# A change to a kernel

A Trainium2 kernel in raw Bass. Each change is traced through the code before it is run; then its result is given, and at the end why.

## The inputs

From the reference program:

~~~python
D_MODEL = 1024
BATCH = 1
SEQ = 512
DEPTH = 1
CHUNK = 64
MEM_LEN = 256
EPS = 1e-6
NEG = -1e30
FOX_HEAD_DIM = 64
D_FOX = 3 * D_MODEL // 4
FOX_HEADS = D_FOX // FOX_HEAD_DIM
Q_BLOCK = 128
D_S5 = 3 * D_MODEL // 4
S5_GROUP = 16
S5_GROUPS = D_S5 // S5_GROUP
S5_STATE = 64
D_MEM = D_MODEL // 2
MEM_HEADS = 4
MEM_HEAD_DIM = D_MEM // MEM_HEADS
N_BRANCH = 3
IN_SIZES = (D_FOX, D_FOX, D_FOX, FOX_HEADS, D_FOX,
            D_S5, D_S5,
            D_MEM, D_MEM,
            N_BRANCH * D_MODEL)
N_IN = sum(IN_SIZES)
DEPTH_2 = 2
HEAD_DIM = 64
A_Q_HEADS = 8
A_KV_HEADS = 2
B_GROUPS = ((128, 1), (512, 4), (2048, 16))
B_HEADS = 4
N_B = len(B_GROUPS)
D_FF = 4 * D_MODEL
GRID_W = 64
ROPE_THETA = 10000.0
A_Q_W = A_Q_HEADS * HEAD_DIM
A_KV_W = A_KV_HEADS * HEAD_DIM
B_W = B_HEADS * HEAD_DIM
IN_SIZES_2 = [A_Q_W, A_KV_W, A_KV_W] + [B_W] * (3 * N_B) + [D_MODEL, D_MODEL]
IN_W = sum(IN_SIZES_2)
IN_SPLITS = [int(v) for v in np.cumsum(IN_SIZES_2)[:-1]]
def setup_inputs(seed=0):
    out = dict(first_inputs(seed))
    for name, value in second_inputs(seed + 1).items():
        if name != "x":
            out[name + "_2"] = value
    return out
def setup_inputs(seed=0):
    import zlib
    import numpy as np
    out = dict(_drawn_inputs(seed))
    spreads = {}
    factors = {'g_norm': 8.0,
     'g_mem_norm': 8.0,
     'g_final': 2.84,
     'b_merge': 8.0,
     'lam_re': 64.0,
     'lam_im': 64.0,
     'log_step': 64.0,
     's5_b_re': 64.0,
     's5_b_im': 64.0,
     's5_c_re': 64.0,
     's5_c_im': 64.0,
     'b_glu': 8.0,
     'g_mix_2': 5.105,
     'q_norm_a_2': 8.0,
     'k_norm_a_2': 8.0,
     'q_norm_b_2': 8.0,
     'k_norm_b_2': 8.0}
    for name, (base, spread) in spreads.items():
        noise = np.random.default_rng([zlib.crc32(name.encode()), seed]).standard_normal(out[name].shape)
        drawn = base * np.exp(spread * noise) if base else spread * noise
        out[name] = __import__('jax').numpy.asarray(drawn.astype(out[name].dtype))
    for name, factor in factors.items():
        out[name] = (out[name] * factor).astype(out[name].dtype)
    return out
~~~

## The kernel

This version passes the check below. Parts that the changes do not touch are left out, as marked.

~~~python
import itertools
import math
import numpy as np
import concourse.bass as bass
from concourse import mybir
F32 = mybir.dt.float32
F32R = mybir.dt.float32r
I32 = mybir.dt.int32
ALU = mybir.AluOpType
ACT = mybir.ActivationFunctionType
AX_X = mybir.AxisListType.X
P = 128
# ... lines 13 to 15 left out
KD = D // P
# ... lines 17 to 45 left out
        self.sem = sem
        self.total = 0
class Stage:
    def __init__(self, K, entry, tensor_entry):
        self.K = K
# ... lines 51 to 73 left out
class Kit:
    def __init__(self, nc):
# ... lines 76 to 78 left out
        self.done = {}
# ... lines 80 to 90 left out
    def sig(self, name):
        if name not in self.signals:
            self.signals[name] = Signal(self.nc.alloc_semaphore(name))
        return self.signals[name]
# ... lines 95 to 134 left out
    def weight_used(self, key, sem, value):
        if key[1] is None:
            self.done[key[0]] = (sem, value)
# ... lines 138 to 140 left out
def load_weights(K, sp):
    for i, (src, _, _, _) in enumerate(K.slabs):
        for turn in K.sync_turns.get(i, ()):
            turn(sp)
        if i >= SLOTS:
# ... lines 146 to 148 left out
            else:
                sp.wait_ge(*K.done[j])
# ... lines 151 to 163 left out
def split_weights(K, pool):
# ... lines 165 to 183 left out
    for j in range(2, len(K.half_at)):
# ... lines 185 to 196 left out
        if i == K.first["f"] and c == 1:
# ... lines 198 to 205 left out
def plan_slabs(K, T):
    halves = 0
    landed = [0] * SLOTS
    K.first = {}
    def add(name, w, rows, col0, cols, split=True, part=None, pairs=False, width=SLAB_W, below=None):
        nonlocal halves
        for c in range(0, cols, width):
# ... lines 213 to 228 left out
            K.first.setdefault(name, len(K.slabs))
# ... lines 230 to 236 left out
    K.ada_after = {}
    K.ada_order = []
    K.ada_slab = {}
    n_ada = [0, 0]
    def ada(l, half=1):
# ... lines 242 to 247 left out
        K.ada_after[key] = len(K.slabs)
        K.ada_slab[len(K.slabs)] = (l, i)
        K.ada_order.append((l, i))
        K.done[len(K.slabs)] = (K.sig("ada_scaled").sem, l * 24 + i + 1)
# ... lines 252 to 285 left out
    for l in range(LAYERS):
# ... lines 287 to 299 left out
        for what, kg in FF_ORDER:
            for c in range(4):
                if what == 1:
                    add(f"ff1{l}{kg}{c}", T["w_ff1_2"][l], dm, 0, FF, part=4 * kg + c)
# ... lines 304 to 309 left out
    K.half_at = {h: key for key, h in K.position.items()}
# ... lines 311 to 318 left out
        ins = K.nc.scalar.activation(w[:, k, :], w[:, k, :], ACT.Copy, scale=K.c_act[:, k:k + 1])
# ... lines 320 to 336 left out
        ins = K.nc.tensor.transpose(K.ps[:, bank, at:at + P], K.ada_acc[:, n % 2, c * P:(c + 1) * P], K.ident)
# ... lines 338 to 347 left out
def tiles_stage(K, tiles, banks, act=None, dve=None, act_on=None, after=None, entry=None, arriving=None, tensor_entry=None, act_lead=4,
                also=None, ahead=None, ada_bank=7, late=None, entry_at=None, waits=None, ada_lead=2, ada_lag=3, back=None, done=0):
    nc, ps = K.nc, K.ps
    made, taken, between = (K.sig(s) for s in ("tile_made", "tile_taken", "act_to_dve"))
    m0, t0, b0 = made.total, taken.total, between.total
    after = after or {}
    N = len(tiles)
    final = {}
    for n, t in enumerate(tiles):
        for m in t:
            if m[5] is not None:
                final[m[5]] = n
                K.weight_used(m[5], made.sem, m0 + n + 1)
# ... lines 361 to 371 left out
    bufs = (ada_bank if ada else 8) // banks
# ... lines 373 to 378 left out
    with K.stage(entry, arriving[2] if arriving else tensor_entry) as block:
        @block.tensor
        def _(pe):
# ... lines 382 to 392 left out
            first = 0
            if arriving is not None:
                first = 2 + done
                size = len(tiles[0])
                per = 1 if tiles[0][0][5][1] is None else 3
                for j in range(0, size, per):
                    pe.wait_ge(arriving[0].sem, arriving[1] + max(j // per + 1, arriving[3]))
                    for n in range(done, done + 2):
                        for x in range(j, j + per):
                            ins = product(n, x)
                        if j + per == size:
                            ins.then_inc(made.sem, 1)
            for n, t in enumerate(tiles):
                if n < first:
# ... lines 407 to 412 left out
                if n in after:
                    pe.wait_ge(taken.sem, t0 + after[n] + 1)
# ... lines 415 to 418 left out
                ins.then_inc(made.sem, 1)
                for s in ada.get(n - ada_lag, []):
                    ada_sum(K, pe, s, ada_bank)
                if back is not None and n - 1 >= back.first:
                    back.turn(pe, n - 1, t0)
            if late is None:
                for s in rest:
                    ada_sum(K, pe, s, ada_bank)
            if back is not None:
                back.turn(pe, N - 1, t0)
        if act is None and (ada or also is not None):
            @block.scalar
            def _(e):
                for n in range(N):
                    for s in ada.get(n, []):
                        ada_scale(K, e, s)
                    if also is not None:
                        also(e, n)
        if act is not None:
            @block.scalar
            def _(e):
                j = 0
                for n in range(N):
                    if not both or n in on:
                        e.wait_ge(made.sem, m0 + n + 1)
# ... lines 444 to 449 left out
                    if also is not None:
                        also(e, n)
                    if back is not None and n >= back.first:
                        back.copy(e, n)
        if dve is not None:
            @block.vector
            def _(e):
                for n in range(N):
                    if ahead is not None:
                        ahead(e, n)
                    early = ada.get(n, []) if n == 0 and arriving is not None else []
                    for s in early:
                        ada_add(K, e, s)
                    e.wait_ge(made.sem, m0 + n + 1)
# ... lines 464 to 466 left out
                    for s in ada.get(n - ada_lag, []):
                        ada_take(K, e, s, ada_bank)
# ... lines 469 to 471 left out
                if late is None:
                    for s in rest:
                        ada_take(K, e, s, ada_bank)
    made.total += N
# ... lines 476 to 478 left out
        K.close(scalar=between)
    n_ada = sum(len(x) for x in ada.values())
    K.sig("ada_taken").total += n_ada
    K.close(tensor=made, vector=taken)
    if n_ada:
        K.close(ada=K.sig("ada_taken"))
class TurnBack:
    def __init__(self, K, first, banks):
        self.K, self.first, self.banks = K, first, banks
        self.turned, self.copied = K.sig("out_turned"), K.sig("out_copied")
        K.xo = K.region("xo", [P, TT, D], 0)
    def turn(self, pe, n, t0):
        K, m = self.K, n - self.first
# ... lines 492 to 497 left out
    def copy(self, e, n):
        K, m = self.K, n - self.first
# ... lines 500 to 502 left out
class Stream:
    def __init__(self, K, tiles, banks, take, arriving=None, also=None):
        self.K, self.tiles, self.banks, self.take_one = K, tiles, banks, take
        self.arriving, self.also = arriving, also
        self.made, self.taken = K.sig("stream_made"), K.sig("stream_taken")
        self.m0, self.t0 = self.made.total, self.taken.total
# ... lines 509 to 511 left out
        for n, t in enumerate(tiles):
            for m in t:
                K.weight_used(m[5], self.made.sem, self.m0 + n + 1)
        self.made.total += len(tiles)
# ... lines 516 to 518 left out
    def feed(self, pe, upto):
        K = self.K
        while self.fed < upto:
            n = self.whole(self.fed)
            j = self.fed - (self.ends[n - 1] if n else 0)
            if self.arriving is not None and n < 2:
                k, x = divmod(self.fed, 6)
                n, j = x // 3, 3 * k + x % 3
                if x == 0:
# ... lines 528 to 533 left out
                    pe.wait_ge(self.arriving[0].sem, self.arriving[1] + k + 1)
# ... lines 535 to 539 left out
            if key not in self.seen and (self.arriving is None or n >= 2):
# ... lines 541 to 544 left out
            if stop:
                ins.then_inc(self.made.sem, 1)
            self.fed += 1
    def take(self, e, upto):
        while self.took < self.whole(upto):
            n = self.took
            e.wait_ge(self.made.sem, self.m0 + n + 1)
            self.take_one(e, n, self.K.ps[:, self.banks[n], :]).then_inc(self.taken.sem, 1)
            self.took += 1
            if self.also is not None:
                self.also(e, n)
def products(bank, rows, cols, pairs, key):
    return [(bank, rows, cols, a, b, key, i == 0, i == len(pairs) - 1) for i, (a, b) in enumerate(pairs)]
def column_tiles(K, slab0, n_tiles, kt, rhs, n=SEQ, bank=0):
    out = []
    for m in range(n_tiles):
        s = slab0
        for _ in range(m // 2):
            s = K.next_slab(s)
        c = (m % 2) * P
        if K.slabs[s][3]:
            hi, lo = K.half(s, m % 2)
            rh, rl = rhs
            pairs = [p for k in range(kt) for p in ((hi[:, k, :], rh[:, k, 0:n]), (hi[:, k, :], rl[:, k, 0:n]),
                                                    (lo[:, k, :], rh[:, k, 0:n]))]
            out.append(products(bank, P, (0, n), pairs, (s, m % 2)))
        else:
            w = K.slot(s)
            out.append(products(bank, P, (0, n), [(w[:, k, c:c + P], rhs[:, k, 0:n]) for k in range(kt)], (s, None)))
    return out
# ... lines 575 to 587 left out
    ins = K.nc.vector.tensor_tensor(sq, x, x, ALU.mult)
# ... lines 589 to 596 left out
class Unnormed:
    def __init__(self, K, src, gain):
        self.K, self.src, self.gain = K, src, gain
# ... lines 600 to 603 left out
    def round_up(self, e, k):
        K = self.K
        K.nc.scalar.activation(K.hT[0][:, k, :], self.src[:, k, :], ACT.Copy, scale=self.gain[:, k:k + 1]
                               ).then_inc(self.high.sem, 1)
    def low_part(self, e, k):
        K = self.K
        e.wait_ge(self.high.sem, self.base + k + 1)
        K.nc.vector.scalar_tensor_tensor(K.hT[1][:, k, :], self.src[:, k, :], self.gain[:, k:k + 1],
                                         K.hT[0][:, k, :].bitcast(F32), ALU.mult, ALU.subtract).then_inc(self.low.sem, 1)
def norm_stage(K, src, gain, dst, shift, sums, last, unnormed, tiles, places, made, take, twice=None):
    nc, v, ps = K.nc, K.nc.vector, K.ps
    tile_banks, turn_bank, root_bank, shift_bank, other_bank, chunk_banks = places
    K.rms_count += 1
    c = K.rms_count
    outer_rstd = K.region(f"outer_rstd{c}", [P, SEQ], 53248)
    rstd = K.region(f"rstd{c}", [P, SEQ], 55296)
    if chunk_banks is None:
        in_sbuf = K.region(f"normed{c}", [P, 2, SEQ], 57344)
        tmp = [in_sbuf[:, k, :] for k in range(2)]
    else:
        tmp = [ps[:, k, :] for k in chunk_banks]
    nar = K.narrow
    turned, root, inverted, spread, copied, scaled, high, low, used = (K.sig(s) for s in (
        "sums_turned", "root_ready", "root_inverted", "rstd_spread", "rstd_copied", "norm_scaled", "norm_high",
        "norm_low", "unnormed_used"))
    t0, o0, i0, w0, c0, s0, h0, l0, u0 = (g.total for g in (turned, root, inverted, spread, copied, scaled, high, low, used))
    taken, outer = K.sig("tile_taken"), K.sig("outer_normed")
    made0 = made.total
    if twice is None:
        with K.stage({}) as block:
            @block.scalar
            def _(e):
                nc.scalar.activation(nar[:, 6, 0:1], K.eps[:, 0:1], ACT.Sqrt)
    with K.stage(tensor_entry={}) as block:
        @block.tensor
        def _(pe):
            def products_of(k):
                pe.wait_ge(unnormed.low.sem, unnormed.base + k + 1)
                for n, t in enumerate(tiles):
                    if k == 0:
                        K.weight_here(pe, t[0][5])
                    for x in range(3 * k, 3 * k + 3):
                        _, rows, cols, lhsT, rhs, _, start, stop = t[x]
                        ins = nc.tensor.matmul(ps[0:rows, tile_banks[n], cols[0]:cols[1]], lhsT, rhs, start=start, stop=stop)
                ins.then_inc(used.sem, 1)
            def shift_of(n, k):
                for x in (3 * k, 3 * k + 2):
                    ins = nc.tensor.matmul(ps[:, shift_bank, 2 * n:2 * n + 2], tiles[n][x][3], K.shift_two[:, k, :],
                                           start=x == 0, stop=x == 3 * KD - 1)
                if k == KD - 1:
                    ins.then_inc(made.sem, 1)
            def turn(bank, parts):
                for t in range(TT):
                    for n, x in enumerate(parts):
                        ins = nc.tensor.matmul(ps[:, bank, t:t + 1], x[:, t * P:(t + 1) * P], K.ones[:, 0:1],
                                               start=n == 0, stop=n == len(parts) - 1)
                ins.then_inc(turned.sem, 1)
            def spread_root(bank, row):
                for t in range(TT):
                    ins = nc.tensor.transpose(ps[:, bank, t * P:(t + 1) * P], nar[:, row, t:t + 1].broadcast_to([P, P]),
                                              K.ident)
                ins.then_inc(spread.sem, 1)
            pe.wait_ge(taken.sem, taken.total - 2)
            for k in range(KD):
                products_of(k)
                if twice is not None:
                    squared, summed = twice[0]
                    for h in (2 * k, 2 * k + 1):
                        shift_of(h // KD, h % KD)
                    if k == 1:
                        pe.wait_ge(taken.sem, taken.total)
                        pe.wait_ge(summed.sem, summed.total)
                        pe.wait_ge(squared.sem, squared.total - 1)
                        turn(turn_bank, (sums, last))
                    if k == 3:
                        pe.wait_ge(inverted.sem, i0 + 1)
                        spread_root(root_bank, 4)
                    if k == 4:
                        pe.wait_ge(squared.sem, squared.total)
                        turn(other_bank, (twice[3], twice[4]))
                    if k == 6:
# ... lines 685 to 695 stand in the diff
                pe.wait_ge(copied.sem, c0 + 1)
        @block.scalar
        def _(e):
            unnormed.round_up(e, KD - 1)
            e.wait_ge(turned.sem, t0 + 1)
            if twice is not None:
                nc.scalar.activation(nar[:, 3, :], ps[:, turn_bank, 0:TT], ACT.Sqrt, bias=K.eps_squared, scale=1.0 / D
                                     ).then_inc(root.sem, 1)
                e.wait_ge(turned.sem, t0 + 2)
                nc.scalar.activation(nar[:, 0, :], ps[:, other_bank, 0:TT], ACT.Sqrt, bias=K.eps[:, 0:1], scale=1.0 / D
                                     ).then_inc(root.sem, 1)
            else:
                nc.scalar.activation(nar[:, 3, :], ps[:, turn_bank, 0:TT], ACT.Sqrt, bias=K.eps[:, 0:1], scale=1.0 / D
                                     ).then_inc(root.sem, 1)
            def round_up(k):
                e.wait_ge(scaled.sem, s0 + k + 1)
                e.wait_ge(used.sem, u0 + k + 1)
                nc.scalar.activation(dst[0][:, k, :], tmp[k % 2], ACT.Identity, bias=shift[:, k:k + 1]
                                     ).then_inc(high.sem, 1)
            for k in range(KD):
                round_up(k)
                if k == 1 and twice is not None:
                    e.wait_ge(spread.sem, w0 + 2)
                    nc.scalar.activation(outer_rstd[:, :], ps[:, other_bank, :], ACT.Copy).then_inc(copied.sem, 1)
        @block.vector
        def _(e):
            unnormed.low_part(e, KD - 1)
            e.wait_ge(root.sem, o0 + 1)
            v.reciprocal(nar[:, 4, :], nar[:, 3, :]).then_inc(inverted.sem, 1)
            def low_part(k):
                e.wait_ge(high.sem, h0 + k + 1)
                v.scalar_tensor_tensor(dst[1][:, k, :], tmp[k % 2], shift[:, k:k + 1], dst[0][:, k, :].bitcast(F32),
                                       ALU.add, ALU.subtract).then_inc(low.sem, 1)
            e.wait_ge(spread.sem, w0 + 1)
            for k in range(KD):
                if k >= 2:
                    e.wait_ge(low.sem, l0 + k - 1)
                v.scalar_tensor_tensor(tmp[k % 2], src[:, k, :], gain[:, k:k + 1],
                                       ps[:, root_bank, :], ALU.mult, ALU.mult).then_inc(scaled.sem, 1)
                if k == 0 and twice is not None:
                    e.wait_ge(root.sem, o0 + 2)
                    v.reciprocal(nar[:, 1, :], nar[:, 0, :]).then_inc(inverted.sem, 1)
# ... lines 738 to 741 left out
            e.wait_ge(made.sem, made0 + len(tiles))
            for n in range(len(tiles)):
                K.link(e, "dve_step", v.tensor_reduce(K.shift_of[:, n:n + 1], ps[:, shift_bank, 2 * n:2 * n + 2], AX_X, ALU.add))
# ... lines 745 to 761 left out
    K.close(tensor=spread)
    before = dict(K.last)
    K.close(scalar=high, vector=low)
    if twice is not None:
        outer.total += 1
        K.close(vector=outer)
    return low, l0, before, 1
def attention_stage(K, steps, probs, turned, first_slab, stream=None, paces=None, beside=None):
# ... lines 770 to 772 left out
    S, M, X, I, Q, T, C, V, N = (K.sig(s) for s in names)
# ... lines 774 to 822 left out
    with K.stage() as block:
# ... lines 824 to 886 left out
        def _(e):
            for i in range(U + LAG + 1):
                if stream is not None:
                    stream.take(e, paces[i])
                if i < U:
# ... lines 892 to 897 left out
                    for u in range(2):
                        nc.scalar.activation(probs[i % P_BUFS][:, u, 0:w], s_view(i, u, w), ACT.Exp,
                                             bias=K.negmax[:, i % 4, u:u + 1],
# ... lines 901 to 923 left out
        def _(e):
            for i in range(U + LAG + 2):
# ... lines 926 to 933 left out
                if i < U:
# ... lines 935 to 942 left out
                    if st["bias"] is not None:
                        for u in range(2):
                            x = nc.vector.tensor_tensor_reduce(
                                out=s_view(i, u, w), in0=s_view(i, u, w), in1=st["bias"](u), scale=1.0, scalar=-3e38,
# ... lines 947 to 973 left out
    K.close(tensor=V, scalar=C, vector=N)
def wide_attention_stage(K, steps, probs, turned, stream, paces):
# ... lines 976 to 978 left out
    S, M, X, I, Q, T, C, V, N = (K.sig(s) for s in names)
# ... lines 980 to 984 left out
    with K.stage() as block:
# ... lines 986 to 1025 left out
        def _(e):
            for i in range(U + 1):
# ... lines 1028 to 1036 left out
                if i < U:
# ... lines 1038 to 1040 left out
                    for u in range(2):
                        nc.scalar.activation(probs[i % 3][:, u, 0:W], scores_of(u), ACT.Exp, bias=K.negmax[:, i % 4, u:u + 1],
# ... lines 1043 to 1046 left out
        def _(e):
            for i in range(U + 1):
# ... lines 1049 to 1056 left out
                if i < U:
                    st = steps[i]
                    e.wait_ge(S.sem, s0 + i + 1)
                    for u in range(2):
                        x = nc.vector.tensor_tensor_reduce(
                            out=scores_of(u), in0=scores_of(u), in1=st["bias"](u), scale=1.0, scalar=-3e38,
# ... lines 1063 to 1075 left out
    K.close(tensor=V, scalar=C, vector=N)
# ... lines 1077 to 1103 left out
def s5_stages(K, T, arriving):
# ... lines 1105 to 1159 left out
    K.fox = dict(qA=qA, kA=kA, vS=vS, forget=forget, causal=causal, memn=memn, here=here, load_forget=load_forget)
# ... lines 1161 to 1176 left out
    K.sync_turns[K.first["u"] + SLOTS] = [load_parameters]
    tiles = []
    for name in ("u", "gs", "q", "k"):
        tiles += column_tiles(K, K.first[name], 6, KD, K.hT)
    tiles += [[m[:5] + ((K.first["f"], 2),) + m[6:] for m in t] for t in column_tiles(K, K.first["f"], 1, KD, K.hT)]
    for i in range(3):
        tiles += token_tiles(K, K.first["v"] + i, K.hT)
# ... lines 1184 to 1191 left out
    def take(e, n, ps):
# ... lines 1193 to 1199 left out
        if n == F_N:
            return nc.scalar.activation(flog, ps[0:FOX_H, :], ACT.Identity, bias=K.b_forget[:, 0:1])
# ... lines 1202 to 1212 left out
    def also(e, n):
# ... lines 1214 to 1229 left out
    stream = Stream(K, tiles, [6 + n % 2 for n in range(len(tiles))], take, arriving, also)
# ... lines 1231 to 1287 left out
    slab0 = K.first["u"]
    K.sync_turns[slab0 + 6] = [first_turn]
    slab_at = lambda x: slab0 + (x // 48 if x < 600 else 13 + (x - 600) // 96)
    for n in range(PARTS):
        K.sync_turns.setdefault(min(slab_at(out_at[n]) + 3, K.first["glu_z0"] + (n == PARTS - 1)), []).append(
            lambda sp, n=n: next_turn(sp, n))
    K.sync_turns.setdefault(K.first["glu_z0"] + 1, []).append(lambda sp: load_y(sp, PARTS - 1))
    K.sync_turns.setdefault(K.first["glu_z2"] + 1, []).append(spread_forget)
    before = dict(K.last)
    part = lambda n: slice(n * G6, (n + 1) * G6)
    shape2 = [P, G6, NC5]
    with K.stage(before, arriving[2]) as block:
# ... lines 1300 to 1361 left out
        def _(e):
# ... lines 1363 to 1375 left out
            def make_sines(n):
# ... lines 1377 to 1382 left out
                nc.scalar.activation(cosj[n % 2][:, :, :], half[:, :, :], ACT.Copy, bias=1.0, scale=-1.0
# ... lines 1384 to 1439 left out
            nc.scalar.activation(fw[:, 2, :], fw[:, 2, :], ACT.Ln, bias=K.one[0:FOX_H, 0:1]).then_inc(ln.sem, 1)
# ... lines 1441 to 1614 left out
    K.close(vector=d_done, tensor=stream.made, scalar=gelu)
    arriving = (gelu, 0, {}, 1)
    tiles = []
    for i in range(3):
        tiles += column_tiles(K, K.first[f"glu_z{i}"], 2, 6, yP)
    th = [R("glu_tmp", [P, SEQ], 83968)[:, :], K.xT[:, 7, :]]
    gated = K.y_s5
    def glu_act(e, n, ps):
        nc.scalar.activation(gated[:, n, :], K.gate[:, n, :], ACT.Tanh, scale=0.5)
        return nc.scalar.activation(th[n % 2], ps[:, 0, :], ACT.Tanh, bias=K.half_b_glu[:, n:n + 1], scale=0.5)
# ... lines 1625 to 1630 left out
    tiles_stage(K, tiles, 1, act=glu_act, dve=glu_dve, arriving=arriving, act_lead=2, ada_lead=0)
def turn_tiles(src_of, n_tiles, blocks):
    return [[(0, P, b * P, src_of(n, b), None, None, True, True) for b in range(blocks)] for n in range(n_tiles)]
def load_stage(K, T):
# ... lines 1635 to 1641 left out
    nar, dst = K.narrow, K.hT
# ... lines 1643 to 1653 left out
    K.g_norm, K.g_mem_norm, K.g_final = col("g_norm", 8), col("g_mem_norm", 8), col("g_final", 8)
    K.s5_d = col("s5_d", 6)
    K.g_mix = [col("g_mix_2", 8, 8 * l) for l in range(LAYERS)]
    K.g_mlp = [col("g_mlp_2", 8, 8 * l) for l in range(LAYERS)]
    K.c_col = col("c_2", 8)
    K.b_ada = [K.cols[:, 1, 48 * l:48 * l + 48] for l in range(LAYERS)]
# ... lines 1660 to 1664 left out
    with K.stage() as block:
# ... lines 1666 to 1696 left out
        def _(e):
# ... lines 1698 to 1706 left out
            nc.scalar.activation(nar[:, 3, :], nar[:, 0, :], ACT.Sqrt, bias=K.eps[:, 0:1], scale=1.0 / D
# ... lines 1708 to 1762 left out
    K.close(loads=ld, tensor=spread, xdve=by_dve, xact=by_act, cols=cols)
    arriving = (low, 0, dict(K.last), 1)
    K.close(scalar=high, vector=low)
# ... lines 1766 to 1776 left out
    K.close(vector=ha, scalar=si)
    return arriving
def fox_stages(K, T):
# ... lines 1780 to 1784 left out
    K.ident_half = ident_half[:, :]
    K.qm = [K.xT[:, 6, :], K.xT[:, 7, :]] + [R(f"qm{i}", [P, SEQ], 36864 + 2048 * i)[:, :] for i in range(2)]
    K.memT = R("memT", [P, KD, MEM], 40960)
# ... lines 1788 to 1800 left out
    K.mk = R("mk", [P, MEM_H, MEM], 0)
    K.mv = R("mv", [P, 2, 512], 12288)
    scored = K.sig("scores_made")
    scored0 = scored.total
    tiles = column_tiles(K, K.first["gf"], 6, KD, K.hT) + column_tiles(K, K.first["qm"], 4, KD, K.hT)
    tiles += column_tiles(K, K.first["mk"], 4, KD, K.memT, n=MEM)
    for i in range(2):
        s = K.first["mv"] + i
# ... lines 1809 to 1815 left out
    before = dict(K.last)
    with K.stage(before, {}) as block:
# ... lines 1818 to 1832 left out
        def _(e):
# ... lines 1834 to 1841 left out
            nc.scalar.activation(nar[:, 8, 0:2], nar[:, 7, 0:2], ACT.Sqrt, bias=K.eps[:, 0:1], scale=1.0 / D
# ... lines 1843 to 1866 left out
    K.close(tensor=turned, scalar=scaled, vector=copied, store=stored, loads=K.sig("fox_loaded"))
# ... lines 1868 to 1870 left out
    for m in range(FOX_H // 2):
        for i in range(TT):
# ... lines 1873 to 1876 left out
            def bias(u, m=m, w=w):
# ... lines 1878 to 1885 left out
            steps.append(dict(width=w, chunks=[(c, min(256, w - c)) for c in range(0, w, 256)], scores=scores,
                              bias=bias, diagonal=causal_half[:, :], values=values,
# ... lines 1888 to 1909 left out
    attention_stage(K, steps, [probs[:, k] for k in range(3)], [turned[:, k] for k in range(2)], K.first["gf"], stream,
# ... lines 1911 to 1915 left out
    K.close(stream=stream.taken, fox_gate=gated)
# ... lines 1917 to 1920 left out
def mem_stages(K, T):
# ... lines 1922 to 1927 left out
    back = K.sig("y_s5_back")
    with K.stage() as block:
        @block.scalar
        def _(e):
            e.dma_start(K.y_s5[:, :, :], K.scratch_y.rearrange("(t p) n -> p t n", p=P)).then_inc(back.sem, 16)
    back.total += 16
    gm = R("gm", [P, 4, SEQ], 53248)
    stream = Stream(K, column_tiles(K, K.first["gm"], 4, KD, K.hT), [(6, 5, 7)[n % 3] for n in range(4)],
# ... lines 1936 to 1944 left out
    for h in range(MEM_H):
        for i in range(0, TT, 2):
# ... lines 1947 to 1950 left out
            steps.append(dict(width=MEM, chunks=[(0, MEM)], scores=scores, bias=None, diagonal=None, values=values,
# ... lines 1952 to 1954 left out
    attention_stage(K, steps, [probs[:, k] for k in range(3)], [turned[:, k] for k in range(2)], K.first["gm"], stream,
                    [24 + 6 * i for i in range(9)] + [84, 96, 96])
    K.close(stream=stream.taken)
    before = dict(K.last)
# ... lines 1959 to 1972 left out
    K.close(vector=gated, scalar=tanh)
# ... lines 1974 to 1984 left out
    def split_fox_and_s5(pool):
# ... lines 1986 to 1988 left out
        pool.wait_ge(back.sem, back.total)
# ... lines 1990 to 2007 left out
    K.close(vector=mem_split, scalar=mem_rounded)
    K.turn_before(K.position[(K.first["merge00g"], 0)], split_fox_and_s5)
# ... lines 2010 to 2012 left out
def merge_tiles(K, branches, n_pairs, names):
    tiles = []
    for mp in range(n_pairs):
        for b, (highs, lows, _, _) in enumerate(branches):
            g, p = names(mp, b)
            ga = column_tiles(K, g, 2, KD, K.hT)
# ... lines 2019 to 2024 left out
def merge_stage(K, branches, names, bias, merged, tmp, parts, tensor_entry):
# ... lines 2026 to 2031 left out
    def act(e, n, ps):
# ... lines 2033 to 2035 left out
        return nc.scalar.activation(tmp[:, n % 4, 0, :], ps[:, 0, :], ACT.Tanh, bias=bias[:, KD * b + m:KD * b + m + 1],
# ... lines 2037 to 2051 left out
    tiles_stage(K, merge_tiles(K, branches, 4, names), 2, act=act, dve=dve, tensor_entry={}, entry_at=(2, tensor_entry),
                waits=waits, ada_lag=2)
    made = K.sig("tile_made")
    with K.stage({}) as block:
        @block.scalar
        def _(e):
            e.wait_ge(made.sem, made.total)
            e.dma_start(K.xT[:, 6:8, :], scratch[:, 6:8, :]).then_inc(xb.sem, 16)
    xb.total += 32
def block_one(K, T, arriving):
    nc, R = K.nc, K.region
    v = nc.vector
    K.y_s5 = R("y_s5", [P, 6, SEQ], 87552)
    K.y_fox = R("y_fox", [P, 6, SEQ], 75264)
    K.y_mem = R("y_mem", [P, 4, SEQ], 67072)
    s5_stages(K, T, arriving)
    fox_stages(K, T)
    before, branches = mem_stages(K, T)
# ... lines 2070 to 2073 left out
    merge_stage(K, branches,
                lambda mp, b: (K.first[f"merge{mp}{b}g"], K.first[f"merge{mp}{b}p"]), K.half_b_merge, merged, tmp, split, before)
    K.close(x_back=K.sig("x_back"))
# ... lines 2077 to 2087 left out
    def out_squares(e, n):
        if n == 0:
            K.link(e, "act_step", nc.scalar.activation(K.g_both, K.g_final, ACT.Square))
            K.link(e, "act_step", nc.scalar.activation(K.g_both, K.g_both, ACT.Sqrt, bias=K.eps[:, 0:1]))
# ... lines 2092 to 2111 left out
    tiles_stage(K, column_tiles(K, K.first["out"], KD, KD, split), 1, dve=out_dve, also=out_squares, ahead=first_gains,
                arriving=(added, merged0 + 16, {}, 6))
    squared.total += 2 * KD
    summed.total += KD - 2
    K.outer = (xq, unnormed, (squared, summed), sums, [square[:, (KD - 1) % 2, x, :] for x in range(2)])
QK = {0: 0, 1: 0, 2: 1, 3: 2, 4: 3, 6: 4, 7: 5, 9: 6, 10: 7}
def qkv_stage(K, l, rope, gn, arriving, gates_scaled, beside=None):
# ... lines 2119 to 2130 left out
    before = dict(K.last)
# ... lines 2132 to 2144 left out
    first = K.first[f"qkv{l}"]
    names = ("qkv_made", "qkv_squared", "qkv_summed", "qkv_root", "qkv_scaled", "qkv_done",
             "qkv_v_taken")
    MA, SQ, SU, RO, SC, DO, VT = (K.sig(s) for s in names)
# ... lines 2149 to 2153 left out
    for x in range(24):
        K.weight_used((first + x // 2, x % 2), MA.sem, b["qkv_made"] + x + 1)
    with K.stage(before, arriving[2]) as block:
        @block.tensor
        def _(pe):
            for g in range(6):
# ... lines 2160 to 2166 left out
                for x in range(4):
                    slab, c = first + 2 * g + x // 2, x % 2
                    K.weight_here(pe, (slab, c))
                    hi, lo = K.half(slab, c)
                    for y in range(2):
                        k = 2 * x + y
                        if g == 0:
                            pe.wait_ge(arriving[0].sem, arriving[1] + k + 1)
                        if g == 0 and beside is not None and k < KD // 2:
                            if k == 0:
                                K.weight_here(pe, beside[0][0][5])
                            for j in (2 * k, 2 * k + 1):
                                pe.wait_ge(arriving[0].sem, arriving[1] + j + 1)
# ... lines 2180 to 2183 left out
                        for t in range(TT):
                            out = K.ps[:, 4 - g % 2 * 4 + t, :]
                            xh, xl = (h[:, k, t * P:(t + 1) * P] for h in K.hT)
# ... lines 2187 to 2194 left out
        def _(e):
            if beside is not None:
                beside[3](e, K.ps[:, beside[1], :])
            for i in range(12):
# ... lines 2199 to 2202 left out
                if i in QK:
# ... lines 2204 to 2208 left out
                    nc.scalar.activation(small[:, q % 2, 1, 0:4 * heads(i)], small[:, q % 2, 0, 0:4 * heads(i)],
                                         ACT.Sqrt, bias=K.eps[:, 0:1], scale=1.0 / HD).then_inc(RO.sem, 1)
# ... lines 2211 to 2259 left out
    K.tok, K.pairs, K.av, K.bv = tok, pairs, av, bv
    K.close(tensor=MA, scalar=VT, vector=DO)
def turn_stage(K, turn, stream, paces, turn_gates, gates_turned):
    nc, ps = K.nc, K.ps
    made, acted, taken = (K.sig(s) for s in ("turn_made", "turn_acted", "turn_taken"))
    m0, a0, t0 = made.total, acted.total, taken.total
    SC, DO, VT = (K.sig(s) for s in ("qkv_scaled", "qkv_done", "qkv_v_taken"))
    done = DO.total - 9
    BUFS, ACTED = 5, 5
    entry = {**K.last, "vector": (DO.sem, DO.total - 2)}
    with K.stage(entry, tensor_entry={}) as block:
        @block.tensor
        def _(pe):
# ... lines 2273 to 2277 left out
            for n, (src, _, after) in enumerate(turn):
                pe.wait_ge(DO.sem, done + after)
# ... lines 2280 to 2286 left out
                ins.then_inc(made.sem, 1)
                stream.feed(pe, paces[n + 1])
        @block.scalar
        def _(e):
# ... lines 2291 to 2293 left out
            for n in range(len(turn)):
                if n < ACTED:
                    e.wait_ge(made.sem, m0 + n + 1)
# ... lines 2297 to 2299 left out
        def _(e):
            e.wait_ge(DO.sem, DO.total)
            e.wait_ge(*gates_turned)
            for n in range(ACTED, len(turn)):
                e.wait_ge(made.sem, m0 + n + 1)
                nc.vector.tensor_copy(turn[n][1], ps[:, n % BUFS, :]).then_inc(taken.sem, 1)
    made.total += len(turn)
    acted.total += ACTED
    taken.total += len(turn) - ACTED
    K.close(tensor=made, scalar=acted, vector=taken)
# ... lines 2310 to 2312 left out
    K.rope = rope, gn
# ... lines 2314 to 2332 left out
def layer(K, T, l):
# ... lines 2334 to 2339 left out
    K.close(gains=ga)
    gate_slab = K.first[f"m{l}0ga"]
    first_gates, gates_made, gates_scaled = column_tiles(K, gate_slab, 2, KD, K.hT), K.sig("first_gates_made"), K.sig("first_gates_scaled")
# ... lines 2343 to 2345 left out
    def scale_gates(e, n, ps, rstd):
        v.tensor_tensor(scaled_gates[n][:, :], ps, rstd, ALU.mult)
        v.tensor_scalar(K.half_shift[:, n:n + 1], K.shift_of[:, n:n + 1], 0.5, None, ALU.mult).then_inc(gates_scaled.sem, 1)
    if l == 0:
        places = ((1, 2), 4, 0, 3, 5, None)
        xq, unnormed, squared, sums, last = K.outer
        arriving = norm_stage(K, xq, gains[:, 3, :], K.hT, ada[:, 0:8], sums[1], last[1], unnormed, first_gates, places,
                              gates_made, scale_gates, (squared, K.g_final, K.xT, sums[0], last[0]))
    else:
        places = ((1,), 4, 0, 3, None, None)
        arriving = norm_stage(K, K.xT, gains[:, 0, :], K.hT, ada[:, 0:8], K.sums, K.square_last, K.unnormed, first_gates[:1],
# ... lines 2357 to 2370 left out
    qkv_stage(K, l, rope, gn, arriving, (gates_scaled.sem, gates_scaled.total), beside)
# ... lines 2372 to 2379 left out
    tiles = []
    for mp in range(4):
        for b in "ab":
            if mp or b == "b":
                tiles += column_tiles(K, K.first[f"m{l}{mp}g{b}"], 2, KD, K.hT)
# ... lines 2385 to 2387 left out
    def turn_gates(e):
        e.wait_ge(gates_scaled.sem, gates_scaled.total)
        for n in range(2):
            shift = {"bias": K.half_shift[:, n:n + 1]} if n < ahead else {}
# ... lines 2392 to 2417 left out
    for j in range(4):
        for i in range(TT):
# ... lines 2420 to 2424 left out
            steps.append(dict(width=SEQ, chunks=[(0, 256), (256, 256)], scores=scores, bias=None, diagonal=None,
# ... lines 2426 to 2429 left out
    K.close(loads=ml)
# ... lines 2431 to 2449 left out
    K.turn_before(K.half_of[K.first[f"m{l}0p"]], split_ya)
# ... lines 2451 to 2456 left out
    for h in range(B_H // 2):
        for i in range(TT):
# ... lines 2459 to 2463 left out
            def bias(u, i=i):
# ... lines 2465 to 2468 left out
            steps.append(dict(width=768, chunks=[(0, 256), (256, 256), (SEQ, P), (SEQ + P, P)], scores=scores,
                              bias=bias, diagonal=None, values=values, place=place, whole=whole, apart=True,
# ... lines 2471 to 2487 left out
    K.close(stream=stream.taken)
# ... lines 2489 to 2510 left out
    tiles = []
    for m in range(KD):
        slab = K.first[f"m{l}{m // 2}p"]
# ... lines 2514 to 2516 left out
    before = dict(K.last)
    tiles_stage(K, tiles, 2, dve=mix_dve, also=mix_high, tensor_entry={x: y for x, y in before.items() if x != "stream"},
                entry_at=(3, {"stream": before["stream"]}), waits={(0, 0): (al.sem, al0 + 4), (0, 12): (yl.sem, yl0 + 2)})
    with K.stage({}) as block:
        @block.vector
        def _(e):
            mixed_low(e, KD - 1)
    xh.total += KD
    xl.total += KD
    xb.total += 16
    K.close(x_back=xb, vector=xl, scalar=xh)
    def residual(m, ps, gate):
        return v.scalar_tensor_tensor(K.xT[:, m, :], ps[:, 0, :], gate[:, m:m + 1], K.xT[:, m, :], ALU.mult, ALU.add)
    K.sums = R(f"squares_summed{l}", [P, SEQ], 97664)[:, :]
    square = R(f"squared{l}", [P, 2, SEQ], 84992)
    K.square_last = square[:, 0, :]
    def out_dve(e, n, ps):
        K.link(e, "dve_step", residual(n, ps, gains[:, 2, :]))
        return add_square(K, e, K.xT[:, n, :], n, square[:, 0, :])
    unnormed = Unnormed(K, K.xT, gains[:, 1, :])
    added = K.sig("tile_taken")
    added0 = added.total
    def mlp_gain(e, n):
        if n == 0:
            if l == 0:
                taken = K.sig("ada_taken")
                e.wait_ge(taken.sem, 20)
            K.link(e, "gains_ready", v.scalar_tensor_tensor(gains[:, 1, :], ada[:, 32:40], 1.0, K.g_mlp[l], ALU.add, ALU.mult))
            factors_ahead(K, e, ada[:, 24:32])
        else:
            unnormed.low_part(e, n - 1)
    def out_high(e, n):
        if n < KD - 1:
            e.wait_ge(added.sem, added0 + n + 1)
            unnormed.round_up(e, n)
    tiles_stage(K, column_tiles(K, K.first[f"out{l}"], KD, KD, split), 1, dve=out_dve, also=out_high, ahead=mlp_gain,
                arriving=(xl, xl0, before, 5))
    K.close(gains=ga)
    rel = R(f"relu{l}", [P, 4, SEQ], 65536)
    first_scaled = K.sig("first_hidden_scaled")
    scaled0 = first_scaled.total
# ... lines 2558 to 2566 stand in the diff
    tiles, place, after, ended, made = [], [], {}, {}, 0
    for what, q in FF_ORDER:
        if what == 2:
            after[len(tiles)] = ended[q]
        for c in range(4):
            x = K.hT if what == 1 else [h[:, q % 2] for h in hid]
            tiles += column_tiles(K, K.first[f"ff{what}{l}{q}{c}"], 2, KD, x)
            for m in (2 * c, 2 * c + 1):
# ... lines 2575 to 2586 stand in the diff
        if what == 2:
            x = residual(m, ps, ada[:, 40:48])
            if q < 3 or l == LAYERS - 1:
                return x
            K.link(e, "dve_step", x)
            return add_square(K, e, K.xT[:, m, :], m, square[:, 0, :])
        sq, r = square[:, j % 2, :], rel[:, j % 4, :]
        hi, lo = (h[:, q % 2, m, :] for h in hid)
        K.link(e, "dve_step", v.tensor_tensor(sq, r, r, ALU.mult))
        K.link(e, "dve_step", v.tensor_copy(hi, sq))
        return v.tensor_tensor(lo, sq, hi.bitcast(F32), ALU.subtract)
    if l + 1 < LAYERS:
        K.unnormed = Unnormed(K, K.xT, gains[:, 0, :])
    hidden0 = added.total
    def next_gains(e, n):
        if l + 1 < LAYERS and n == last_eight:
            mix_gains(K, e, l + 1)
        elif l + 1 < LAYERS and n > last_eight:
            K.unnormed.low_part(e, n - 1 - last_eight)
    def next_high(e, n):
        if l + 1 < LAYERS and last_eight <= n < len(tiles) - 1:
            e.wait_ge(added.sem, hidden0 + n + 1)
# ... lines 2609 to 2615 stand in the diff
    with K.stage({}) as block:
        @block.sync
        def _(sp):
            for a, b in ((0, 2), (2, 4), (4, 6), (6, 7), (7, 8)):
                sp.wait_ge(copied.sem, b)
                sp.dma_start(by_residue[:, :, a * P:b * P], K.xo[:, :, a * P:b * P]).then_inc(st.sem, 16)
            sp.wait_ge(st.sem, 16 * 5)
def build(nc, T, out):
    K = Kit(nc)
    K.const = nc.alloc_sbuf_tensor("const", [P, 3 * P + 64], F32)
    K.ident, K.ones, K.swap = (K.const[:, i * P:(i + 1) * P] for i in range(3))
    K.counts = K.const[:, 3 * P:3 * P + 64]
    K.cols = nc.alloc_sbuf_tensor("cols", [P, 2, P], F32)
    K.eps = nc.alloc_sbuf_tensor("eps", [P, 1], F32)
    K.one = K.ones[:, 0:1]
    K.b_forget = nc.alloc_sbuf_tensor("b_forget_col", [FOX_H, 1], F32)
    K.half_b_glu = nc.alloc_sbuf_tensor("half_b_glu", [P, 6], F32)
    K.half_b_merge = nc.alloc_sbuf_tensor("half_b_merge", [P, 24], F32)
    K.c_act = nc.alloc_sbuf_tensor("c_act", [P, KD], F32)
    K.ada = nc.alloc_sbuf_tensor("ada", [P, LAYERS, 48], F32)
    K.ada_acc = nc.alloc_sbuf_tensor("ada_acc", [P, 2, SLAB_W], F32)
    K.gains = nc.alloc_sbuf_tensor("gains", [P, 4, KD], F32)
    K.narrow = nc.alloc_sbuf_tensor("narrow", [P, 14, TT], F32)
    K.ada_col = K.narrow[:, 13, :].rearrange("p (a b) -> p a b", a=2)
    K.shift_of, K.half_shift = K.narrow[:, 2, 0:2], K.narrow[:, 2, 2:4]
    K.g_both = K.narrow[:, 10:12, :].rearrange("p a b -> p (a b)")
    K.eps_squared = K.narrow[:, 12, 0:1]
    K.rowsum = nc.alloc_sbuf_tensor("rowsum", [P, 4, 2], F32)
    K.rowrec = nc.alloc_sbuf_tensor("rowrec", [P, 4, 2], F32)
    small_at = nc.sbuf_base
    K.small = nc.alloc_sbuf_tensor("small", [P, 2, 4, 16], F32)
    if nc.sbuf_base - small_at != 4 * 2 * 4 * 16:
        raise ValueError(f"small's place: {small_at} to {nc.sbuf_base}")
    K.shift_two = nc.alloc_sbuf_tensor_at("shift_two", [P, KD, 2], F32R, offset=small_at + 4 * 3 * 16)
    K.negmax = nc.alloc_sbuf_tensor("negmax", [P, 4, 2], F32)
    K.rowmax = nc.alloc_sbuf_tensor("rowmax", [P, 4, 2], F32)
    x_at = nc.sbuf_base
    K.xT = nc.alloc_sbuf_tensor("xT", [P, KD, SEQ], F32)
    x_end = nc.sbuf_base
    if x_end - x_at != 4 * KD * SEQ:
        raise ValueError(f"x's place: {x_at} to {x_end}")
    K.x_high = nc.alloc_sbuf_tensor_at("x_high", [P, KD, SEQ], F32R, offset=x_at)
    K.hT = tuple(nc.alloc_sbuf_tensor(f"hT_{x}", [P, KD, SEQ], F32R) for x in ("high", "low"))
    K.ring = nc.alloc_sbuf_tensor("ring", [P, SLOTS, SLAB], F32)
    K.ring_hi, K.ring_lo = (nc.alloc_sbuf_tensor(f"ring_{x}", [P, 2, KD, SLAB_W], F32R) for x in ("high", "low"))
    K.ps = nc.alloc_psum_tensor("ps", [P, 8, 512], F32)
    base = (nc.sbuf_base + 63) // 64 * 64
    K.scratch_u = nc.dram_tensor("scratch_u", (768, SEQ), F32, kind="Internal").ap()
    K.gate = K.xT[:, 0:6, :]
    K.scratch_x = nc.dram_tensor("scratch_x", (D, SEQ), F32, kind="Internal").ap()
    K.scratch_q = nc.dram_tensor("scratch_q", (768, SEQ), F32, kind="Internal").ap()
    K.scratch_k = nc.dram_tensor("scratch_k", (768, SEQ), F32, kind="Internal").ap()
    K.scratch_v = nc.dram_tensor("scratch_v", (SEQ, 768), F32, kind="Internal").ap()
    K.scratch_f = nc.dram_tensor("scratch_f", (FOX_H, SEQ), F32, kind="Internal").ap()
    K.scratch_y = nc.dram_tensor("scratch_y", (768, SEQ), F32, kind="Internal").ap()
    def region(name, shape, offset, dtype=F32):
        return nc.alloc_sbuf_tensor_at(name, shape, dtype, offset=base + offset)
    K.region = region
    plan_slabs(K, T)
    with nc.Block(no_gpsimd_drain=True) as block:
        K.block = block
# ... lines 2677 to 2734 left out
~~~

## The check

Each version is built for the chip and then run in the instruction-level simulator with its race detector on. The run must end, and the outputs must be finite and agree with the reference within bounds. A version can fail by a data race, a semaphore race, a deadlock, NaN or inf, wrong values, a read of memory that it has not written, or a refusal by the build. The simulator fills memory that was never written with NaN and refuses most reads of bytes that still belong to an earlier tile.

## Change 1, to the kernel above

~~~diff
--- before.py
+++ after.py
@@ -685,11 +685,12 @@
                         pe.wait_ge(inverted.sem, i0 + 2)
                         spread_root(other_bank, 1)
                 else:
-                    shift_of(0, k)
-                    if k == 2:
+                    for h in range(len(tiles) * k, len(tiles) * (k + 1)):
+                        shift_of(h // KD, h % KD)
+                    if k == (2 if len(tiles) == 1 else 1):
                         pe.wait_ge(taken.sem, taken.total)
                         turn(turn_bank, (sums, last))
-                    if k == 4:
+                    if k == (4 if len(tiles) == 1 else 2):
                         pe.wait_ge(inverted.sem, i0 + 1)
                         spread_root(root_bank, 4)
             if twice is not None:
@@ -2558,9 +2559,9 @@
     def scale_first(e, n, ps, rstd):
         v.tensor_tensor(rel[:, n, :], ps, rstd, ALU.mult).then_inc(first_scaled.sem, 1)
     arriving = norm_stage(K, K.xT, gains[:, 1, :], K.hT, ada[:, 24:32], K.sums, K.square_last, unnormed,
-                          column_tiles(K, K.first[f"ff1{l}00"], 1, KD, K.hT), ((0,), 4, 7, 5, None, (3, 6)), K.sig("tile_made"),
+                          column_tiles(K, K.first[f"ff1{l}00"], 2, KD, K.hT), ((0, 1), 4, 7, 5, None, (3, 6)), K.sig("tile_made"),
                           scale_first)
-    first_scaled.total += 1
+    first_scaled.total += 2
     if l + 1 < LAYERS:
         rope_loads(K, T, l + 1)
     hid = [R(f"hidden_{x}{l}", [P, 2, KD, SEQ], i * 32768, F32R) for i, x in enumerate(("high", "low"))]
@@ -2575,12 +2576,12 @@
                 place.append((what, q, m, made))
                 made += what == 1
         ended[q] = len(tiles) - 1
-    after[5] = 0
+    after[5] = 1
     last_eight = len(tiles) - KD
     def ff_act(e, n, ps):
-        if n == 0:
-            e.wait_ge(first_scaled.sem, scaled0 + 1)
-            return nc.scalar.activation(rel[:, 0, :], rel[:, 0, :], ACT.Relu, bias=K.shift_of[:, 0:1])
+        if n < 2:
+            e.wait_ge(first_scaled.sem, scaled0 + n + 1)
+            return nc.scalar.activation(rel[:, n, :], rel[:, n, :], ACT.Relu, bias=K.shift_of[:, n:n + 1])
         return nc.scalar.activation(rel[:, place[n][3] % 4, :], ps[:, 0, :], ACT.Relu)
     def ff_dve(e, n, ps):
         what, q, m, j = place[n]
@@ -2609,7 +2610,7 @@
             K.unnormed.round_up(e, n - last_eight)
     back = TurnBack(K, len(tiles) - KD, (7, 6)) if l == LAYERS - 1 else None
     tiles_stage(K, tiles, 1, act=ff_act, dve=ff_dve, act_on=lambda n: place[n][0] == 1, after=after, ahead=next_gains,
-                also=next_high, done=1, arriving=arriving, ada_bank=7 if back is None else 6, back=back)
+                also=next_high, done=2, arriving=arriving, ada_bank=7 if back is None else 6, back=back)
 def store_stage(K, out):
     st, copied = K.sig("stored"), K.sig("out_copied")
     by_residue = out[0].rearrange("(i j) d -> i j d", j=4)
~~~

### Trace

1. The hunks in order.
   - `norm_stage`, `else` branch: `shift_of` runs `len(tiles)` chunks per `k`; for two tiles `turn` moves to k = 1 and `spread_root` to k = 2. Touches bank 5 columns, `made`, `turned`, `spread`.
   - MLP call: two column tiles, banks `(0, 1)`, turn bank 4, root 7, shift 5, chunk banks `(3, 6)`; `first_scaled.total += 2`.
   - `after[5] = 1` instead of 0.
   - `ff_act`: tiles 0 and 1 take the scaled `rel` and bias `shift_of[:, n]`.
   - `tiles_stage(... done=2 ...)` instead of 1.

2. Loop arithmetic of the shift sums. With two tiles, k = 0 gives h = 0, 1; k = 3 gives h = 6, 7; k = 4 gives h = 8, 9; k = 7 gives h = 14, 15. So tile 0's sums run in k = 0..3 and tile 1's in k = 4..7. `start=x == 0` for n = 1 clears the bits of bank 5 when tile 0's columns are finished; the Trainium skill's PSUM page says `first_mm` clears bits and not data, so columns 0:2 survive. With one tile the range is h = k, which is the former call exactly, so layer 1's qkv norm is unchanged. The weights: `K.weight_here(pe, t[0][5])` runs for both tiles at k = 0, before any shift product. This part holds.

3. Does moving `turn` to k = 1 and `spread_root` to k = 2 make a cycle? The turn waits `taken.total`, which belongs to the previous stage and needs nothing from this block. ScalarE issues `unnormed.round_up(e, KD - 1)`, then waits `turned`, then takes the root. VectorE does `low_part(e, KD - 1)`, then waits `root` and increments `inverted`. PE at k = 2 waits `i0 + 1`, whose chain goes back to the turn at k = 1. No cycle. `spread_root(root_bank, 4)` writes bank 7 after `taken.total`, so the eighth tile of the out stage has been read.

4. Are banks 0 and 1 free at the start? PE waits `taken.total - 2`, which means out tiles 0..5 have been taken, and out tile 1 was the holder of bank 1. Bank 1 is in neither the chunk banks, turn, root nor shift. This closes.

5. Semaphore counts. `made` gets +1 at h = 7 and +1 at h = 15, two in all. VectorE waits `made0 + len(tiles)` = made0 + 2, and `tiles_stage` counts `made.total += N` with tiles 0 and 1 included. `first_scaled` gets one increment per `scale_first`, matching `+= 2`; `ff_act` waits `scaled0 + 1` and `scaled0 + 2`. `rel` has four slots and the bias `shift_of` has two columns, both written by the reduce loop over `len(tiles)`. The counts agree.

6. Does `made` still mean tile 0 is finished? In `shift_of`, `if k == KD - 1: ins.then_inc(made.sem, 1)` fires for tile 0 in outer trip k = 3. But `products_of(4)` to `products_of(7)` still multiply tile 0's weights: `for n, t in enumerate(tiles)` takes `x in range(3 * k, 3 * k + 3)`. `tiles_stage` records `K.weight_used(m[5], made.sem, m0 + n + 1)`, so tile 0's key `(s, 0)` is declared used at m0 + 1. That value is reached after trip 3, with twelve reads of that half still to come. The former single tile had its increment in trip 7, behind `products_of(7)`. The body for split keys and the Pool's waits are left out, so whether Pool refills that place in the interval cannot be seen; this is a probable race on the weight half.

7. Now `done=2` in the arriving loop. `first = 2 + done` = 4, and `for n in range(done, done + 2)` gives tiles 2 and 3, where it used to give 1 and 2. `size` is 24 and `per` is 3 because the key has a half index. For j = 0 the wait is `arriving[1] + max(1, arriving[3])` = l0 + 1, as `norm_stage` returns `low, l0, before, 1`. So PE starts tiles 2 and 3 as soon as chunk 0 of `dst` is finished.

8. Which bank does tile 3 use? `bufs = (ada_bank if ada else 8) // banks` is 7 or 8 with `banks` = 1. The bank line inside `product` is left out, but every printed number fits bank n % bufs: tiles 0 and 1 sit in `(0, 1)`, and `after[5]` guards tile 5 against shift bank 5. Tile 2 is in bank 2 and tile 3 in bank 3.

9. Who else uses bank 3 then? `tmp = [ps[:, k, :] for k in chunk_banks]` with `(3, 6)` gives tmp[0] = bank 3. Even chunks k = 0, 2, 4, 6 are written there by VectorE: `v.scalar_tensor_tensor(tmp[k % 2], ...).then_inc(scaled.sem, 1)`. ScalarE reads them in `round_up`, VectorE in `low_part`.
   - PE leaves `norm_stage` after k = 7 of `products_of`, with `twice` None and no `copied` wait. `entry`'s tensor side is `arriving[2]` = `before`, taken from `K.last` before `high` and `low` are closed, so no entry wait on `low` is printed.
   - At l0 + 1 only chunk 0 has been finished. PE then writes bank 3 with `start` for tile 3.
   - VectorE waits `low` l0 + 1 before writing chunk 2 to the same bank, the same count that releases PE. Nothing orders the two.
   - On later trips PE's chunk c waits only for low c + 1, while chunk 2, 4 or 6 may be in bank 3.

10. Does any wait separate them? `after` holds entries for tile 5 and the `ff2` starts; it is tested in the loop for n ≥ first, hence not for tile 3 in the arriving loop. Formerly tiles 1 and 2 used banks 1 and 2 there, and tile 3 came in the ordinary loop, after low l0 + 8. The PSUM page of the Trainium skill says a TensorE write with another engine's access of the same bank and quadrant collides. Here the bytes are also the same, so the values would be damaged as well.

11. `after[5] = 1`: tile 5 waits for `taken` t0 + 2, later than before and after the shift reduce. Tiles 0 and 1 do not depend on tile 5, so it closes.

12. Weighing: step 9 is met whenever the feed-forward stage starts, in the first layer, with PE and VectorE released by the same `low` count on one bank. Step 6 is a second possible race. Wrong values would only follow from these. The forecast is an unordered PSUM access, bank 3, tile 3's products against the normed chunk.

Verdict before the run: it fails with a data race (chance of passing: 4 in 100).

### Result

The version failed with a data race.

~~~text
RaceCondition: Single-core race (core 0)
WRITE(ring_high) without proper synchronization with prior op READ(ring_high) which is PE instruction #5313, but this WRITE is only synchronized with PE instructions through #5311.
Prior Instruction I-9877 :  PE Matmult out=[dt.float32@ps_set:[[4096, 128], [1, 512]]] in=[dt.float32r@hT_low_set+2048:[[4096, 128], [1, 512]], dt.float32r@ring_high_set+3072:[[4096, 128], [1, 128]]] start_tensor_calc=False stop_tensor_calc=False tile_size=(128, 128) tile_position=(0, 0) 
Current Instruction I-20747 :  PL TensorScalarPtr out=[dt.float32r@ring_high_set+3072:[[4096, 128], [256, 2], [1, 128]]] in=[dt.float32@ring_set+1024:[[6144, 128], [256, 2], [1, 128]], 1, 1] op0=AluOpType.mult reverse0=False op1=AluOpType.mult reverse1=False apply_transpose=False is_tensor_scalar_addr=False is_scalar_tensor_tensor=False is_tensor_tensor_scan=False negate_second_output=False 
~~~

## Trying a fix

Step 6 found it. PE #5311 is the second shift matmul of h = 7 and signals `made`; #5313 is tile 0's k = 4 product with `hT_low`. Pool refills that half at `ring_high_set+3072`. Both increments belong behind `products_of(7)`. Step 9's bank 3 conflict also needs mending: bank 4 is free after the root.

~~~diff
--- before.py
+++ after.py
@@ -651,5 +651,5 @@
                     ins = nc.tensor.matmul(ps[:, shift_bank, 2 * n:2 * n + 2], tiles[n][x][3], K.shift_two[:, k, :],
                                            start=x == 0, stop=x == 3 * KD - 1)
-                if k == KD - 1:
+                if n == len(tiles) - 1 and k >= KD - len(tiles):
                     ins.then_inc(made.sem, 1)
             def turn(bank, parts):
@@ -2560,5 +2560,5 @@
         v.tensor_tensor(rel[:, n, :], ps, rstd, ALU.mult).then_inc(first_scaled.sem, 1)
     arriving = norm_stage(K, K.xT, gains[:, 1, :], K.hT, ada[:, 24:32], K.sums, K.square_last, unnormed,
-                          column_tiles(K, K.first[f"ff1{l}00"], 2, KD, K.hT), ((0, 1), 4, 7, 5, None, (3, 6)), K.sig("tile_made"),
+                          column_tiles(K, K.first[f"ff1{l}00"], 2, KD, K.hT), ((0, 1), 4, 7, 5, None, (4, 6)), K.sig("tile_made"),
                           scale_first)
     first_scaled.total += 2
~~~

For two tiles both increments now fall on h = 14 and 15, behind every product, with the same total; one tile keeps its former place. VectorE writes bank 4 only after `root` and `spread`, and tile 4 starts after low l0 + 8, so tiles 2 and 3 meet no chunk. The main risk is `first` = 4: an `ada_sum` due at n = 3 may be skipped by left-out lines, which would deadlock. Chance of passing: 66 in 100.

The patched version passed the check.

The run shows only that the patched version passes with both hunks together; neither was run alone, and the patched version was not run on a chip. It cures the fault: the late increments hold tile 0's half through `products_of(7)` and give up only its early release. The condition also moves tile 0's increment in the `twice` branch, formerly trip 3. That #5311 signals `made` is inferred from the printed order of the matmuls: two places before tile 0's k = 4 product with `hT_low` stands the last shift matmul of h = 7. The banks of tiles 2 to 4 are a guess at the left-out bank line in `product`.

## Why change 1 failed

The rule that decides the case is in the code: `K.weight_used(m[5], made.sem, m0 + n + 1)` makes `made` a promise that tile n's weight half has been read for the last time, so the increment behind which Pool refills the half must follow the tile's last product and not only its last shift sum.

Before the change the MLP norm had one tile, whose increment stood in trip 7 behind `products_of(7)`. Pool's wait lines are left out; the message shows how far its write is ordered.

The second rule, for bank 3, was not shown by a run of its own: a chunk bank must not be the bank of a tile that the arriving loop starts before the later chunks are finished.

A chip could be harmed: the Trainium skill's overview calls unsynchronised access to one memory a real hazard.

The trace in hindsight. The forecast was reached mainly by another fault: step 12 put bank 3 first and called the weight half "a second possible race". Step 6 holds the reported cause, and its count of twelve remaining products of tile 0 (4 trips × 3) is right.

Step 12 is false in naming "bank 3, tile 3's products against the normed chunk": the reported pair is Pool's write and PE's read of `ring_high`, inside `norm_stage`.

The result settles step 6's doubt about Pool's refill. Steps 6 and 8 rested on left-out lines, Pool's waits and `product`'s bank. Step 8's "7 or 8" overlooks the printed `ada_bank=7 if back is None else 6`, by which `bufs` could be 6 in the last layer; tile 3 would be in bank 3 all the same. The bank 3 race stays likely, not run on its own; the patched version moves the chunk banks to `(4, 6)`, so it lacks it.

To carry over. When a loop of sums is interleaved so that one tile's completion count fires in an earlier trip, check every other use of that count, here the release of a weight half, against reads still issued in later trips.
